# A change to a kernel

A Trainium2 kernel in raw Bass. Each change is traced through the code before it is run; then its result is given, and at the end why.

## The inputs

From the reference program:

~~~python
D_MODEL = 1024
BATCH = 1
SEQ = 256
DEPTH = 2
DEC_BATCH = 8
DEC_SEQ = 1
PAST_LEN = 2048
PAGE_SIZE = 128
SSD_HEADS = 16
SSD_HEAD_DIM = 64
SSD_INNER = SSD_HEADS * SSD_HEAD_DIM
SSD_GROUPS = 2
SSD_STATE = 128
SSD_CONV_DIM = SSD_INNER + 2 * SSD_GROUPS * SSD_STATE
CONV_WIDTH = 4
CHUNK = 128
LRU_HEADS = 16
LRU_BLOCK = 64
LRU_WIDTH = LRU_HEADS * LRU_BLOCK
LRU_C = 8.0
MIX_WIDTH = SSD_INNER + LRU_WIDTH
IN_WIDTH = SSD_INNER + SSD_CONV_DIM + SSD_HEADS + 2 * LRU_WIDTH
D_FF = 2816
N_EXPERTS = 8
TOP_K = 2
D_FF_EXPERT = 3584
N_DENSE = (DEPTH + 1) // 2
N_MOE = DEPTH // 2
EPS = 1e-6
kernel_name = "hymba_ssd_rglru_moe_step"
~~~

The reference program's inputs, by name, type and shape:

~~~text
x_prompt: float32 [1, 256, 1024]
x_sample: float32 [8, 1, 1024]
state_ssd: float32 [2, 8, 16, 64, 128]
state_ssd_conv: float32 [2, 8, 3, 1536]
state_lru: float32 [2, 8, 1024]
state_lru_conv: float32 [2, 8, 3, 1024]
ln_mix: float32 [2, 1024]
w_in: float32 [2, 1024, 4624]
ssd_conv_w: float32 [2, 4, 1536]
ssd_conv_b: float32 [2, 1536]
ssd_dt_bias: float32 [2, 16]
ssd_A_log: float32 [2, 16]
ssd_D: float32 [2, 16]
ssd_norm: float32 [2, 1024]
lru_conv_w: float32 [2, 4, 1024]
lru_conv_b: float32 [2, 1024]
lru_w_a: float32 [2, 16, 64, 64]
lru_b_a: float32 [2, 1024]
lru_w_x: float32 [2, 16, 64, 64]
lru_b_x: float32 [2, 1024]
lru_lambda: float32 [2, 1024]
lru_norm: float32 [2, 1024]
w_out: float32 [2, 2048, 1024]
ln_ffn: float32 [2, 1024]
ffn_w_gate: float32 [1, 1024, 2816]
ffn_w_up: float32 [1, 1024, 2816]
ffn_w_down: float32 [1, 2816, 1024]
moe_w_router: float32 [1, 1024, 8]
moe_w_gate: float32 [1, 8, 1024, 3584]
moe_w_up: float32 [1, 8, 1024, 3584]
moe_w_down: float32 [1, 8, 3584, 1024]
ln_final: float32 [1024]
~~~

## The kernel

This version passes the check below. Parts that the changes do not touch are left out, as marked.

~~~python
from contextlib import ExitStack
import concourse.bass as bass
from concourse import mybir
P = 128
F32 = mybir.dt.float32
F32R = mybir.dt.float32r
I32 = mybir.dt.int32
ALU = mybir.AluOpType
ACT = mybir.ActivationFunctionType
AX = mybir.AxisListType
LAYERS = 2
D = 1024
KD = D // P
TP, NB = 256, 8
T = TP + NB
Q = 128
NC = TP // Q
HEADS, HD, GROUPS, NS = 16, 64, 2, 128
CW = 4
XBC = 1536 // P
XT = 1024 // P
# ... lines 22 to 37 left out
SP, PE, ACTE, DVE = (mybir.EngineType.SP, mybir.EngineType.PE, mybir.EngineType.Activation, mybir.EngineType.DVE)
PASSES = 3
JOBS = NE * PASSES
PA = dict(ln_mix=0, conv_w=8, conv_b=56, ssd_norm=68, lru_norm=76, ln_ffn=84, b_a=92, b_x=100, lam=108)
# ... lines 42 to 45 left out
class BankPlan:
    def __init__(self):
        self.count = [0] * 8
        self.where = {}
    def add(self, bank, *name):
        assert name not in self.where, name
        self.where[name] = (bank, self.count[bank])
        self.count[bank] += 1
BA, BB, BN, Q0, Q1, Q2, Q3, Q4 = range(8)
SCAL_TILE = 4
XL_FIRST = 3
LRU_GATES_AT = 2
LRU_EXP_AT = 3
LRU_MULT_AT = 7
SAM_AT_Z = {-1: 0, 1: 1, 3: 2, 5: 3, 7: 4}
SAM_AT_GATE = {1: 5, 3: 6, 4: 7}
DECAY_AT_Z = {0: 0, 2: 1, 4: 2, 6: 3, 8: 4}
# ... lines 63 to 68 stand in the diff
    def tile(*name):
        pl.add((BA, BB)[tiles[0] % 2], *name)
        tiles[0] += 1
    samples = [0] * LAYERS
    def sample(l):
        pl.add((BN, Q0)[samples[l] % 2], "sam", l, samples[l])
        samples[l] += 1
    for m in range(KD):
        tile("x", m)
    for i in range(4):
        pl.add(Q0 + i, "par", i)
    for l in range(LAYERS):
        pl.add(BN, "ln_mix", l)
# ... lines 82 to 84 left out
        for m in range(XT):
            tile("xl", l, m)
            if m == SCAL_TILE:
                pl.add(Q0, "scal", l)
        for c in range(NC):
            for h in range(2):
                pl.add(Q1 + 2 * c + h, "xtok", l, c, h)
        pl.add(BN, "btok", l)
        pl.add(Q0, "cb", l)
        for c in range(NC):
            for g in range(GROUPS):
                pl.add(Q1 + 2 * c + g, "state", l, c, g)
        for i in range(5):
            pl.add((Q1, Q2, Q3, Q4, BN)[i], "rows", l, i)
        for i in range(2):
            pl.add((BN, Q0)[i], "final", l, i)
        sample(l)
        for g in range(GROUPS):
            tile("inter", l, g)
        for m in range(XT):
            tile("z", l, m)
            pl.add(Q1 + m % 4, "cum", l, m)
# ... lines 107 to 111 left out
                    tile("gx", l, mt)
        for m in range(XT):
            tile("gate", l, m)
            if m in SAM_AT_GATE:
                sample(l)
            if m == INTRA_AT:
# ... lines 118 to 130 stand in the diff
        if l == 0:
            for m in range(FT):
                tile("fg", m)
                tile("fu", m)
            for m in range(KD):
                tile("fd", m)
    pl.add(Q0, "logits")
    for t in range(3):
        for h in range(2):
            pl.add(Q1 + (2 * t + h) % 4, "hntok", t, h)
            pl.add((BA, BB)[(tiles[0] + h) % 2], "xtokf", t, h)
    pl.add(Q0, "rank")
    for i in range(2):
        pl.add(Q3 + i, "gather", i)
    return pl, tiles[0]
PLAN, TILES = plan_fills()
def dense_units():
    units = []
    def proj(kind, w, l, col, m_tiles, k_parts, last):
        for m in range(0, m_tiles, 2):
            for k0, kn in k_parts:
                units.append((w, l, k0, kn, col + m * P, last(m + 1)))
    for l in range(LAYERS):
# ... lines 154 to 160 stand in the diff
                units.append(("ffn_w_up", 0, 0, KD, m * P, ("fu", m + 1)))
            proj("fd", "ffn_w_down", 0, 0, KD, [(0, 8), (8, 8), (16, 6)], lambda m: ("fd", m))
    return units
UNITS = dense_units()
def expert_stream():
    out = []
# ... lines 167 to 178 left out
def trunk(nc, a, o):
    with ExitStack() as ctx:
        def sb(name, shape, dt=F32):
            return ctx.enter_context(nc.sbuf_tensor(name, shape, dt))
        def sem(name):
            return ctx.enter_context(nc.semaphore(name))
# ... lines 185 to 187 left out
        mean_d = sb("mean_d", [P, P])
        mean_g = sb("mean_g", [P, P])
        causal = sb("causal", [P, P])
        before = sb("before", [P, P])
# ... lines 192 to 194 left out
        sam_bc = sb("sam_bc", [P, 2, 4 * P])
        eps = sb("eps", [P, 1])
        scratch1 = sb("scratch1", [P, 1])
        w_router = sb("w_router", [P, KD, NE])
# ... lines 199 to 206 left out
        rs = sb("rs", [P, 3, T])
# ... lines 208 to 217 left out
        ypart = sb("ypart", [P, XT, NB, 8])
        ysam = sb("ysam", [P, XT, NB])
# ... lines 220 to 222 left out
        arena = mixer_ctx.enter_context(nc.sbuf_tensor("arena", [P, 27200], F32))
# ... lines 224 to 242 left out
        seg = carve(HEADS, NC, Q)
        xc = carve(XBC, T)
# ... lines 245 to 247 left out
        ig = carve(XT, T)
# ... lines 249 to 252 left out
        ysz = carve(XT, T)
# ... lines 254 to 258 left out
        ygl = carve(XT, T)
        dtx = carve(NC, HEADS, HD)
        hrow = arena[:, at[0] - NC * HEADS * HD:at[0] - NC * HEADS * HD + XT * P]
# ... lines 262 to 264 left out
        ytok = carve(NC, HEADS, HD)
        r_at = at[0]
        rg = carve(XT, T)
# ... lines 268 to 271 left out
        th = carve(XT, T)
# ... lines 273 to 276 left out
        states = carve(2, XT, NS)
        htf = carve(HEADS * HD)
        prod = htf.rearrange("p (m n) -> p m n", n=NS)
# ... lines 280 to 358 left out
        mult_arg = sem("mult_arg")
        mult_ready = sem("mult_ready")
        h_ready = sem("h_ready")
        sdecay_ready = sem("sdecay_ready")
        st_new = sem("st_new")
# ... lines 364 to 369 stand in the diff
        mix_ready = sem("mix_ready")
        final_out = sem("final_out")
        rows_out = sem("rows_out")
        hrows_out = sem("hrows_out")
        copies_out = sem("copies_out")
# ... lines 375 to 378 left out
        z_ready = sem("z_ready")
        yssd_ready = sem("yssd_ready")
        ylru_ready = sem("ylru_ready")
# ... lines 382 to 409 left out
        w_view = {k: a[k].rearrange("l (k p) n -> l p k n", p=P)
                  for k in ("w_in", "w_out", "ffn_w_gate", "ffn_w_up", "ffn_w_down")}
# ... lines 412 to 414 left out
        def col(l, table, name, i=0):
            base = 0 if table is PA else PA_ROWS
            c = base + table[name] + i
            return par[:, l, c:c + 1]
# ... lines 419 to 423 left out
            return par[:, l, c0:c0 + 192].rearrange("p (b k m) -> p k m b", b=NB, k=3)[:, k]
        moe0 = PLAN.count
        G_BANK, U_BANK, T_BANK, S_BANK = BA, BB, BN, Q0
        Y_BANKS, X_BANKS = (Q1, Q2), (Q3, Q4)
        block = ctx.enter_context(nc.Block())
# ... lines 429 to 434 stand in the diff
            eng.dma_start(x_in[0:NB, 2, :], a["x_sample"].rearrange("b a d -> (b a) d")).then_inc(x_landed, 16)
            np_loads = 0
            def rows(view, tile, r0, n):
                nonlocal np_loads
                eng.dma_start(par_in[r0:r0 + n, tile, :], view).then_inc(par_landed, 16)
                np_loads += 1
            for l in range(LAYERS):
                one = lambda name: a[name][l].rearrange("(m p) -> m p", p=P)
                for name, src in (("ln_mix", "ln_mix"), ("conv_b", "ssd_conv_b"), ("ssd_norm", "ssd_norm"),
                                  ("lru_norm", "lru_norm"), ("ln_ffn", "ln_ffn"), ("b_a", "lru_b_a"),
                                  ("b_x", "lru_b_x"), ("lam", "lru_lambda")):
                    v = one(src)
                    rows(v, 7 * l, PA[name], v.shape[0])
                rows(a["ssd_conv_w"][l].rearrange("k (m p) -> (k m) p", p=P), 7 * l, PA["conv_w"], CW * XBC)
# ... lines 449 to 459 left out
        def _(sp):
            for i, (w, l, k0, kn, c, last) in enumerate(UNITS):
# ... lines 462 to 465 left out
                dst = wring[:, s, 0:kn * 256].rearrange("p (k n) -> p k n", k=kn)
                sp.dma_start(dst, w_view[w][l, :, k0:k0 + kn, c:c + 256]).then_inc(w_landed[s], 16)
            def load(slot, view, e, k0, kn, c, cn):
                dst = wring[:, slot, :].rearrange("p (k n) -> p k n", k=kn)
                src = view[bass.ds(e, 1), :, k0:k0 + kn, c:c + cn].rearrange("a p k n -> p (a k) n")
                sp.dma_start(dst, src).then_inc(w_landed[slot], 16)
# ... lines 472 to 494 left out
        def _(pool):
            for dst, name in ((dt_bias, "ssd_dt_bias"), (a_neg, "ssd_A_log"), (d_skip, "ssd_D")):
                pool.dma_start(dst[:, :], a[name].rearrange("l h -> h l"), allow_slow_non_contiguous=True).then_inc(heads_landed, 16)
# ... lines 498 to 505 left out
            for dst, src, op, fill_with, base, pattern, mult in (
# ... lines 507 to 511 left out
                nc.gpsimd.affine_select(out=dst, in_=src, compare_op=op, fill=fill_with, base=base,
                                        pattern=pattern, channel_multiplier=mult).then_inc(consts_ready, 1)
            nc.gpsimd.memset(mean_d[:, :], 1.0 / D).then_inc(consts_ready, 1)
# ... lines 515 to 519 left out
            def load_states(l, b):
                pool.dma_start(states[:, b % 2, :, :], st_view(a["state_ssd"], l, b)
                               ).then_inc(st_landed[b % 2], 16)
            for l in range(LAYERS):
# ... lines 524 to 544 left out
                pool.dma_start(conv_p[l, 0], crow[0:3, :]).then_inc(rows_out, 16)
                pool.dma_start(conv_s[l, :, 2, :], crow[3:11, :]).then_inc(rows_out, 16)
                pool.dma_start(lconv_p[l, 0], lrow[0:3, :]).then_inc(rows_out, 16)
                pool.dma_start(lconv_s[l, :, 2, :], lrow[3:11, :]).then_inc(rows_out, 16)
                for i in range(2):
                    b, n = fill("final", l, i)
# ... lines 551 to 574 stand in the diff
                for i in range(2):
                    b, n = fill("hrows", l, i)
                    pool.wait_ge(evac[b], n + 1)
                pool.dma_start(lru_p[l], hrow[0:1, :]).then_inc(hrows_out, 16)
                pool.dma_start(lru_s[l], hrow[1:9, :]).then_inc(hrows_out, 16)
            pool.wait_ge(hrows_out, LAYERS * 32)
# ... lines 581 to 598 left out
        def _(pe):
            def begin(*name):
                b, n = fill(*name)
                if n:
                    pe.wait_ge(evac[b], n)
                return bank[b]
            def done(ins, *name):
                ins.then_inc(full[fill(*name)[0]], 1)
            def evacuated(*name):
                b, n = fill(*name)
                pe.wait_ge(evac[b], n + 1)
            def mm(out, lhsT, rhs, start=True, stop=True):
                return nc.tensor.matmul(out, lhsT, rhs, start=start, stop=stop)
            def flip(out, in_):
                k = in_.shape[0]
                return nc.tensor.transpose(out, in_, ident[0:k, 0:k])
            def unit_landed(i):
                s = slot_of_unit(i)
                before_it = sum(slot_of_unit(x) == s for x in range(i))
# ... lines 618 to 639 left out
            def mean_square(name, weight, squares, ready):
                out = begin(*name)
                for i, s in enumerate(squares):
                    ready(i)
                    ins = mm(out[:, 0:T], weight, s, start=i == 0, stop=i == len(squares) - 1)
                done(ins, *name)
# ... lines 646 to 660 left out
            for l in range(LAYERS):
# ... lines 662 to 713 left out
                for i in range(5):
                    out = begin("rows", l, i)
                    src = raw if i < 3 else xlraw
                    for q in range(4):
                        m = 4 * i + q if i < 3 else 4 * (i - 3) + q
                        ins = flip(out[0:11, q * P:(q + 1) * P], src[:, m, TP:TP + 11])
                    done(ins, "rows", l, i)
                for i in range(2):
                    out = begin("final", l, i)
                    evacuated("state", l, 1, i)
                    for q in range(4):
                        ins = flip(out[:, q * P:(q + 1) * P], htf[:, (4 * i + q) * P:(4 * i + q + 1) * P])
                    done(ins, "final", l, i)
                spread_sample(l, 0)
                for g in range(GROUPS):
                    out = begin("inter", l, g)
                    evacuated("state", l, 0, g)
                    done(mm(out[:, :], xc[:, XT + 2 + g, Q:2 * Q], ht0[:, 512 * g:512 * g + 512]), "inter", l, g)
                for m in range(XT):
                    project(("z", l, m), l, m, "z", lambda k: hn[:, k], KD)
                    out = begin("cum", l, m)
                    for i in range(2):
                        h = 2 * m + i
                        ins = mm(out[:, i * TP:(i + 1) * TP], ident[0:HEADS, h:h + 1].to_broadcast([HEADS, P]),
                                 dts[:, CUM, 0:TP])
                    done(ins, "cum", l, m)
                    if m in SAM_AT_Z:
                        spread_sample(l, SAM_AT_Z[m])
                    if m == LRU_GATES_AT:
                        pe.wait_ge(conv_ready, 22 * l + 22)
                        pe.wait_ge(gatew_landed, 64 * (l + 1))
                        for mt in range(XT):
                            for i, kind in enumerate(("ga", "gx")):
                                out = begin(kind, l, mt)
                                done(mm(out[:, 0:T], gate_w[:, i, mt, :], xlc[:, mt, :]), kind, l, mt)
                for m in range(XT):
                    project(("gate", l, m), l, m, "gate", lambda k: hn[:, k], KD)
                    if m in SAM_AT_GATE:
                        spread_sample(l, SAM_AT_GATE[m])
                    if m == INTRA_AT:
                        for c in range(NC):
                            for g in range(GROUPS):
                                out = begin("intra", l, c, g)
                                pe.wait_ge(seg_done, 8 * l + 4 * g + 4)
                                for i in range(8):
# ... lines 759 to 787 stand in the diff
                if l == 0:
                    for m in range(FT):
                        project(("fg", m), 0, m, "fg", lambda k: hn[:, k], KD, normed(m == 0, 8))
                        project(("fu", m), 0, m, "fu", lambda k: hn[:, k], KD)
                    for m in range(KD):
                        project(("fd", m), 0, m, "fd", lambda k: hid[:, k], FT,
                                (lambda k: evacuated("fu", k)) if m == 0 else None)
            out = begin("logits")
            pe.wait_ge(hn_ready, 32)
            pe.wait_ge(heads_landed, 64)
            for t in range(3):
                n = P if t < 2 else NB
                for k in range(KD):
                    ins = mm(out[0:n, t * NE:(t + 1) * NE], hn[:, k, t * P:t * P + n], w_router[:, k, :],
                             start=k == 0, stop=k == KD - 1)
            done(ins, "logits")
            for t in range(3):
                n = P if t < 2 else NB
                for h in range(2):
                    for kind, src in (("hntok", hn), ("xtokf", xT)):
                        out = begin(kind, t, h)
                        for i in range(4):
                            ins = flip(out[0:n, i * P:(i + 1) * P], src[:, 4 * h + i, t * P:t * P + n])
                        done(ins, kind, t, h)
            out = begin("rank")
# ... lines 813 to 818 left out
            done(ins, "rank")
# ... lines 820 to 872 left out
            def job(j):
                for s in range(STEPS):
# ... lines 875 to 884 left out
                    if s > 0:
                        down(s - 1, j, STREAM.index(("d", s - 1, 0)), n - 1)
# ... lines 887 to 889 left out
                def ready(i):
# ... lines 891 to 893 left out
                gather(ready, lambda ins, i: ins.then_inc(full[X_BANKS[i]], 1))
                pe.wait_ge(selg_ready, j + 1)
                pe.wait_ge(evac[S_BANK], moe0[S_BANK] + j * SCATTERS + 6)
                for t in range(3):
                    n = P if t < 2 else NB
                    ins = flip(bank[S_BANK][:, t * P:t * P + n], sel_g[0:n, t, :])
                ins.then_inc(full[S_BANK], 1)
                down(STEPS - 1, j, STREAM.index(("d", STEPS - 1, 0)), j * STEPS + STEPS - 1)
# ... lines 902 to 915 left out
        def _(act):
            def filled(*name):
                b, n = fill(*name)
                act.wait_ge(full[b], n + 1)
                return bank[b]
            def evacd(ins, *name):
                ins.then_inc(evac[fill(*name)[0]], 1)
            def evacuated(*name):
                b, n = fill(*name)
                act.wait_ge(evac[b], n + 1)
            def f(out, in_, fn=ACT.Copy, **kw):
                return nc.scalar.activation(out, in_, fn, **kw)
            def rms(name, i):
                out = filled(*name)
# ... lines 930 to 936 stand in the diff
                    v = states[:, b % 2, mt, :]
                    ins = f(v, v, scale=hexp[:, mt, b:b + 1])
                ins.then_inc(sdecay_ready, 1)
            load_inputs(act)
            act.wait_ge(consts_ready, 8)
            for m in range(KD):
                evacuated("x", m)
                f(sq[:, m], xT[:, m], ACT.Square).then_inc(sq_ready, 1)
            for l in range(LAYERS):
                rms(("ln_mix", l), 0)
# ... lines 947 to 953 left out
                for m in range(XBC + 1):
                    if m < XBC:
                        evacd(f(raw[:, m, 3:], filled("xbc", l, m)[:, 0:T]), "xbc", l, m)
                    if m > 0:
                        act.wait_ge(conv_ready, 22 * l + m)
                        f(xc[:, m - 1, 0:TP], xc[:, m - 1, 0:TP], ACT.Silu).then_inc(xc_ready, 1)
                act.wait_ge(conv_ready, 22 * l + 13)
                f(xc[:, :, TP:T], xc[:, :, TP:T], ACT.Silu).then_inc(xc_ready, 1)
# ... lines 962 to 965 left out
                for m in range(XL_FIRST):
                    evacd(f(xlraw[:, m, 3:], filled("xl", l, m)[:, 0:T]), "xl", l, m)
                act.wait_ge(dt_ready, l + 1)
                for c in range(NC):
                    f(dts[:, DEC, c * Q:(c + 1) * Q], dts[:, CUM, c * Q:(c + 1) * Q], ACT.Exp, scale=-1.0,
                      bias=dts[:, CUM, (c + 1) * Q - 1:(c + 1) * Q])
                f(sdt[:, 0:NB], dts[:, DTA, TP:T], ACT.Exp)
                f(dts[:, 3, 0:1], dts[:, CUM, TP - 1:TP], ACT.Exp).then_inc(dec_ready, 1)
                for m in range(XL_FIRST, XT):
                    evacd(f(xlraw[:, m, 3:], filled("xl", l, m)[:, 0:T]), "xl", l, m)
                evacuated("scal", l)
                f(ecum[:, :], tok[:, 4, :], ACT.Exp).then_inc(ecum_ready, 1)
                evacd(f(btok.rearrange("p c g n -> p (c g n)"), filled("btok", l)[:, :]), "btok", l)
                for g in range(GROUPS):
                    evacd(f(ht0[:, 512 * g:512 * g + 512], filled("state", l, 0, g)[:, :]), "state", l, 0, g)
                for i in range(5):
                    out = filled("rows", l, i)
                    dst = crow[0:11, 512 * i:512 * i + 512] if i < 3 else lrow[0:11, 512 * (i - 3):512 * (i - 3) + 512]
                    evacd(f(dst, out[0:11, :]), "rows", l, i)
                for i in range(2):
                    evacd(f(stf[:, 4 * i:4 * i + 4, :].rearrange("p m n -> p (m n)"), filled("final", l, i)[:, :]),
                          "final", l, i)
                for m in range(XT + 1):
                    if m < XT:
                        evacd(f(ysz[:, m, :], filled("z", l, m)[:, 0:T]), "z", l, m)
                    if m > 0:
                        evacuated("cum", l, m - 1)
                        f(seg[:, 2 * m - 2:2 * m], seg[:, 2 * m - 2:2 * m], ACT.Exp).then_inc(segexp_ready, 1)
                    if m in DECAY_AT_Z:
                        start_sample(l, DECAY_AT_Z[m])
                    if m == LRU_GATES_AT:
                        act.wait_ge(rows_out, 64 * (l + 1))
                        act.wait_ge(final_out, 16 * (l + 1))
                        for mt in range(XT):
                            evacd(f(rg[:, mt, :], filled("ga", l, mt)[:, 0:T], ACT.Sigmoid, bias=col(l, PA, "b_a", mt)),
                                  "ga", l, mt)
                            evacd(f(ig[:, mt, :], filled("gx", l, mt)[:, 0:T], ACT.Sigmoid, bias=col(l, PA, "b_x", mt)),
                                  "gx", l, mt)
                        for i in range(2):
                            evacuated(("ga", "gx")[i], l, XT - 1)
                    if 0 <= m - LRU_EXP_AT < XT // 2:
                        pair = (2 * (m - LRU_EXP_AT), 2 * (m - LRU_EXP_AT) + 1)
                        for mt in pair:
# ... lines 1009 to 1014 stand in the diff
                        start_sample(l, DECAY_AT_GATE[m])
                    if m == INTRA_AT:
                        act.wait_ge(mult_arg, l + 1)
                        f(th[:, :, :], th[:, :, :], ACT.Sqrt).then_inc(mult_ready, 1)
# ... lines 1019 to 1037 stand in the diff
                rms(("ln_ffn", l), 0)
                if l == 0:
                    for m in range(FT):
                        evacd(f(silu_t[:, m % 2, :], filled("fg", m)[:, 0:T], ACT.Silu), "fg", m)
                    for m in range(KD):
                        evacuated("fd", m)
                        f(sq[:, m], xT[:, m], ACT.Square).then_inc(sq_ready, 1)
            def high_part(i):
                return f(xg_hi[:, i], bank[X_BANKS[i]][:, :]).then_inc(xg_hi_ready, 1)
            for t in range(3):
                n = P if t < 2 else NB
                for h in range(2):
                    evacd(f(acc[0:n, t, 512 * h:512 * h + 512], filled("xtokf", t, h)[0:n, :]), "xtokf", t, h)
# ... lines 1051 to 1055 left out
            def used(j, p):
# ... lines 1057 to 1062 left out
                elif mat == "d":
# ... lines 1064 to 1073 left out
            def job(j, first_split=0):
                for p in range(PER_JOB + SPLITS):
# ... lines 1076 to 1084 left out
                    if (mat, h) == ("g", 1):
# ... lines 1086 to 1088 left out
                        f(act_g[:, s % 2, :], bank[G_BANK][:, :], ACT.Silu).then_inc(evac[G_BANK], 1)
# ... lines 1090 to 1112 left out
            for t in range(3):
                n = P if t < 2 else NB
                act.wait_ge(acc_done, 2 * t + 2)
                f(square_t[0:n, :], acc[0:n, t, :], ACT.Square, accum_out=ssum[0:n, t:t + 1]).then_inc(act_step, 1)
# ... lines 1117 to 1120 left out
        def _(dve):
            steps = [0]
            V = nc.vector
            def link(ins):
                steps[0] += 1
                ins.then_inc(dve_step, 1)
                dve.wait_ge(dve_step, steps[0])
            def filled(*name):
                b, n = fill(*name)
                dve.wait_ge(full[b], n + 1)
                return bank[b]
            def evacd(ins, *name):
                ins.then_inc(evac[fill(*name)[0]], 1)
            def evacuated(*name):
                b, n = fill(*name)
                dve.wait_ge(evac[b], n + 1)
            def stt(out, in0, scalar, in1, op0=ALU.mult, op1=ALU.add):
                return V.scalar_tensor_tensor(out=out, in0=in0, scalar=scalar, in1=in1, op0=op0, op1=op1)
            def tt(out, in0, in1, op):
                return V.tensor_tensor(out, in0, in1, op)
            def over(ap, *shape):
                return ap.unsqueeze(len(ap.shape)).broadcast_to(list(ap.shape) + list(shape))
            def softplus_tail(u, w, lw):
                link(V.tensor_scalar(w, w, -1.0, TINY, ALU.add, ALU.add))
                link(V.reciprocal(w, w))
                link(stt(lw, lw, TINY, w, ALU.add, ALU.mult))
# ... lines 1147 to 1149 left out
            for m in range(KD):
                evacd(V.tensor_copy(xT[:, m, :], filled("x", m)[:, 0:T]), "x", m)
            for g in range(4):
                out = filled("par", g)
                for i in range(4 * g, min(4 * g + 4, 14)):
                    l, r = i // 7, par_rows(i)
                    c0 = sum(par_rows(x) for x in range(i % 7))
                    ins = V.tensor_copy(par[:, l, c0:c0 + r], out[:, (i % 4) * P:(i % 4) * P + r])
                evacd(ins, "par", g)
                evacuated("par", g)
            def normed(name, l, gain):
                evacuated(*name)
                link(V.reciprocal(rs[:, 0, :], rs[:, 0, :]))
                for k in range(KD):
                    stt(hn[:, k, :], xT[:, k, :], col(l, PA, gain, k), rs[:, 0, :], ALU.mult, ALU.mult
                        ).then_inc(hn_ready, 1)
            def conv(l, src, dst, table, w, b, tiles, m):
                link(V.tensor_scalar(dst[:, m, 0:TP], src[:, m, 0:TP], col(l, table, w, m), col(l, table, b, m),
                                     ALU.mult, ALU.add))
                for k in range(1, CW):
                    ins = stt(dst[:, m, 0:TP], src[:, m, k:k + TP], col(l, table, w, k * tiles + m), dst[:, m, 0:TP])
# ... lines 1171 to 1173 left out
            def conv_sample(l, src, dst, table, w, b, tiles, state):
                c0 = (0 if table is PA else PA_ROWS)
                cols = lambda name, i: par[:, l, c0 + table[name] + i:c0 + table[name] + i + tiles]
                t0, t1 = cs_t[:, 0, 0:tiles, :], cs_t[:, 1, 0:tiles, :]
                link(tt(t0, state(l, 0), over(cols(w, 0), NB), ALU.mult))
                for k in range(1, CW):
                    x = state(l, k) if k < CW - 1 else src[:, :, 3 + TP:3 + T]
                    link(tt(t1, x, over(cols(w, k * tiles), NB), ALU.mult))
                    link(tt(t0, t0, t1, ALU.add))
                tt(dst[:, :, TP:T], t0, over(cols(b, 0), NB), ALU.add).then_inc(conv_ready, 1)
            def state(l, b):
                dve.wait_ge(sdecay_ready, 8 * l + b + 1)
                st = states[:, b % 2]
                for m in range(XT):
# ... lines 1188 to 1193 stand in the diff
                    lam = par[:, :, PA["lam"]:PA["lam"] + XT]
                    dve.wait_ge(lam_step, 1)
                    link(V.tensor_scalar(a_neg[:, :], a_neg[:, :], -1.0, None, ALU.mult))
                    stt(lam_t[:, 0], lam, -1.0, lam, ALU.mult, ALU.min).then_inc(lam_step, 1)
                    dve.wait_ge(lam_step, 3)
                    V.tensor_scalar(lam_t[:, 2], lam_t[:, 1], 1.0, None, ALU.add).then_inc(lam_step, 1)
# ... lines 1200 to 1207 left out
                for m in range(XBC):
                    evacuated("xbc", l, m)
                    conv(l, raw, xc, PA, "conv_w", "conv_b", XBC, m)
                conv_sample(l, raw, xc, PA, "conv_w", "conv_b", XBC, ssd_state_cols)
                out = filled("dt", l)
                evacd(V.tensor_scalar(dts[:, 0, :], out[0:HEADS, 0:T], dt_bias[:, l:l + 1], None, ALU.add), "dt", l)
                evacuated("dt", l)
                stt(dts[:, 1, :], dts[:, 0, :], -1.0, dts[:, 0, :], ALU.mult, ALU.min).then_inc(dt_arg, 1)
# ... lines 1216 to 1219 left out
                link(stt(dts[:, DT, :], dts[:, 0, :], 0.0, dts[:, 3, :], ALU.max, ALU.add))
                link(V.tensor_scalar(dts[:, DTA, :], dts[:, DT, :], a_neg[:, l:l + 1], None, ALU.mult))
                for c in range(NC):
                    ins = V.tensor_tensor_scan(dts[:, CUM, c * Q:(c + 1) * Q], ones[0:HEADS, :],
                                               dts[:, DTA, c * Q:(c + 1) * Q], 0.0, ALU.mult, ALU.add)
                ins.then_inc(dt_ready, 1)
                V.tensor_copy(sdt[:, NB:2 * NB], dts[:, DT, TP:T])
# ... lines 1227 to 1229 left out
                for m in range(XT):
                    if m == XL_FIRST:
                        dve.wait_ge(dec_ready, l + 1)
                        tt(dts[:, WDEC, 0:TP], dts[:, DT, 0:TP], dts[:, DEC, 0:TP], ALU.mult)
# ... lines 1234 to 1252 left out
                out = filled("cb", l)[:, :].rearrange("p (i t) -> p i t", t=Q)
                evacd(tt(cbm.rearrange("p c g t -> p (c g) t"), out,
                         causal[:, :].unsqueeze(1).broadcast_to([P, 4, Q]), ALU.mult), "cb", l)
                for g in range(GROUPS):
                    evacuated("state", l, 0, g)
                    hs = slice(512 * g, 512 * g + 512)
                    link(tt(htf[:, hs].rearrange("p (h d) -> p h d", d=HD), ht0[:, hs].rearrange("p (h d) -> p h d", d=HD),
                            over(tok[:, 6, 8 * g:8 * g + 8], HD), ALU.mult))
                    out = filled("state", l, 1, g)
                    evacd(tt(htf[:, hs], htf[:, hs], out[:, :], ALU.add), "state", l, 1, g)
                dve.wait_ge(ecum_ready, l + 1)
                for g in range(GROUPS):
                    out = filled("inter", l, g)[:, :].rearrange("p (h d) -> p h d", d=HD)
                    evacd(tt(ytok[:, 1, 8 * g:8 * g + 8, :], out, over(ecum[:, 8 * g:8 * g + 8], HD), ALU.mult),
                          "inter", l, g)
                for m in range(XT + 1):
                    if m < XT:
                        out = filled("cum", l, m)
                        for i in range(2):
                            h = 2 * m + i
                            for c in range(NC):
                                ins = V.tensor_scalar(seg[:, h, c, :], out[:, i * TP + c * Q:i * TP + (c + 1) * Q],
                                                      tok[:, 3 * c + 1, h:h + 1], 0.0, ALU.subtract, ALU.min)
                        evacd(ins, "cum", l, m)
                    if m > 0:
                        dve.wait_ge(segexp_ready, 8 * l + m)
                        g = (m - 1) // 4
                        v = seg[:, 2 * m - 2:2 * m]
                        tt(v, v, cbm[:, :, g, :].unsqueeze(1).broadcast_to([P, 2, NC, Q]), ALU.mult
                           ).then_inc(seg_done, 1)
                    if m in STATE_AT_Z:
                        state(l, STATE_AT_Z[m])
                    if m == LRU_MULT_AT:
                        dve.wait_ge(lru_exp, XT * (l + 1))
                        for m0, m1_ in ((0, 3), (3, 6), (6, 8)):
                            n = (m1_ - m0) * T
                            flat = lambda x: x[:, m0:m1_, :].rearrange("p m t -> p (m t)")
                            tmp = rs.rearrange("p m t -> p (m t)")[:, 0:n]
                            link(tt(tmp, flat(rg), flat(rg), ALU.mult))
                            ins = stt(flat(th), tmp, 1.0, flat(th), ALU.add, ALU.mult)
                            if m1_ < XT:
                                link(ins)
                        ins.then_inc(mult_arg, 1)
# ... lines 1296 to 1306 stand in the diff
                for m in range(XT):
# ... lines 1308 to 1316 stand in the diff
                        m = 2 * i + q
# ... lines 1318 to 1344 stand in the diff
                if l == 0:
                    for m in range(FT):
                        evacuated("fg", m)
                        evacd(tt(hid[:, m, :], silu_t[:, m % 2, :], filled("fu", m)[:, 0:T], ALU.mult), "fu", m)
                    for m in range(KD):
                        evacd(tt(xT[:, m, :], xT[:, m, :], filled("fd", m)[:, 0:T], ALU.add), "fd", m)
# ... lines 1351 to 1353 left out
            evacd(V.tensor_copy(logit[0:NB, 2, :], out[0:NB, 2 * NE:3 * NE]), "logits")
            evacuated("logits")
            for t in range(3):
                l_f = logit[:, t, :].unsqueeze(1).broadcast_to([P, NE, NE])
# ... lines 1358 to 1361 left out
            low = low_index[:, :, :].unsqueeze(1).broadcast_to([P, 3, NE, NE])
            link(tt(cmp_b[:, :, :, :], cmp_b[:, :, :, :], low, ALU.mult))
            link(tt(cmp_a[:, :, :, :], cmp_a[:, :, :, :], cmp_b[:, :, :, :], ALU.add))
            link(V.reduce_sum(picked[:, :, :], cmp_a[:, :, :, :], AX.X))
            link(V.tensor_scalar(picked[:, :, :], picked[:, :, :], float(1.5), None, ALU.is_lt))
            tt(picked[:, :, :], picked[:, :, :], over(valid[:, :], NE), ALU.mult).then_inc(picks_ready, 1)
            link(V.reduce_max(m1[:, :], logit[:, :, :], AX.X))
            tt(ex[:, :, :], logit[:, :, :], over(m1[:, :], NE), ALU.subtract).then_inc(max_ready, 1)
            for t in range(3):
                n = P if t < 2 else NB
                for h in range(2):
                    evacd(V.tensor_copy(hntok[0:n, t, 512 * h:512 * h + 512], filled("hntok", t, h)[0:n, :]),
# ... lines 1374 to 1377 left out
            link(V.reduce_sum(gsum[:, :], gates[:, :, :], AX.X))
            link(V.tensor_scalar(gsum[:, :], gsum[:, :], TINY, None, ALU.max))
            link(V.reciprocal(gsum[:, :], gsum[:, :]))
            link(tt(gates[:, :, :], gates[:, :, :], over(gsum[:, :], NE), ALU.mult))
            out = filled("rank")
            link(V.reduce_max(most[:, 0:1], out[:, 3 * NE:4 * NE], AX.X))
            evacd(V.tensor_copy(position[:, :, :], out[:, 0:3 * NE].rearrange("p (t e) -> p t e", e=NE)), "rank")
            evacuated("rank")
# ... lines 1386 to 1496 left out
    arrays, ins, outs = {}, {}, []
# ... lines 1498 to 1500 left out
        ins[name] = nc.dram_tensor(f"in_{name}", v.shape, mybir.dt.from_np(v.dtype), kind="ExternalInput").ap()
# ... lines 1502 to 1506 left out
~~~

## The check

Each version is built for the chip and then run in the instruction-level simulator with its race detector on. The run must end, and the outputs must be finite and agree with the reference within bounds. A version can fail by a data race, a semaphore race, a deadlock, NaN or inf, wrong values, a read of memory that it has not written, or a refusal by the build. The simulator fills memory that was never written with NaN and refuses most reads of bytes that still belong to an earlier tile. The race detector takes semaphore waits and drains, with what follows from them, as order. Queue order serves between TensorE's matmuls and transposes, except in the row-tile case below; on another engine it does not order a compute instruction's write after an earlier compute instruction's read, whatever the distance. It also counts as data races, when nothing orders them, two engines on one PSUM bank and 32-partition quadrant, reads included; two matmuls from different row tiles of one tiling mode into one bank and quadrant; and two Pool instructions in which different Q7 cores both read or both write the same 16 partitions, the cores being counted from each operand's start partition. A wait on an engine's compute instruction covers its earlier compute instructions. Most reads of SBUF or PSUM bytes last written under another tensor's name are refused, padding included.

## Change 1, to the kernel above

~~~diff
--- before.py
+++ after.py
@@ -63,6 +63,10 @@
 DECAY_AT_GATE = {2: 5, 4: 6, 5: 7}
 STATE_AT_Z = {1: 0, 3: 1, 5: 2, 7: 3}
 INTRA_AT = 1
+YT_AT = 3
+HROWS_AT = 5
+LRU_EARLY = 6
+BY_VECTOR = (5, 7)
 def plan_fills():
     pl = BankPlan()
     tiles = [0]
@@ -118,13 +122,15 @@
                 for c in range(NC):
                     for g in range(GROUPS):
                         pl.add(Q1 + 2 * c + g, "intra", l, c, g)
-        for i in range(4):
-            pl.add(Q1 + i, "yT", l, i)
+            if m == YT_AT:
+                for i in range(4):
+                    pl.add(Q1 + i, "yT", l, i)
+            if m == HROWS_AT:
+                for i in range(2):
+                    pl.add(Q2 + i, "hrows", l, i)
+        pl.add(Q1, "lru_norm", l)
         for g in range(GROUPS):
             pl.add((BN, Q0)[g], "ssd_norm", l, g)
-        pl.add(Q1, "lru_norm", l)
-        for i in range(2):
-            pl.add(Q2 + i, "hrows", l, i)
         for m in range(KD):
             tile("out", l, m)
         pl.add(BN, "ln_ffn", l)
@@ -154,7 +160,7 @@
         whole = [(0, KD)]
         for kind, col, n in (("xbc", COL_XBC, XBC), ("xl", COL_XL, XT), ("z", COL_Z, XT), ("gate", COL_GATE, XT)):
             proj(kind, "w_in", l, col, n, whole, lambda m, kind=kind, l=l: (kind, l, m))
-        proj("out", "w_out", l, 0, KD, [(0, 8), (8, 8)], lambda m, l=l: ("out", l, m))
+        proj("out", "w_out", l, 0, KD, [(8, 8), (0, 8)], lambda m, l=l: ("out", l, m))
         if l == 0:
             for m in range(0, FT, 2):
                 units.append(("ffn_w_gate", 0, 0, KD, m * P, ("fg", m + 1)))
@@ -364,6 +370,7 @@
         ysam_ready = sem("ysam_ready")
         half_done = sem("half_done")
         prod_ready = sem("prod_ready")
+        vprod_ready = sem("vprod_ready")
         ysq_ready = sem("ysq_ready")
         lsq_ready = sem("lsq_ready")
         nrm_ready = sem("nrm_ready")
@@ -429,6 +436,13 @@
         def slot_of_unit(i):
             return (i - len(UNITS)) % RING
         landed0 = [sum(slot_of_unit(i) == s for i in range(len(UNITS))) for s in range(RING)]
+        def c_read(eng, l, b):
+            if b in BY_VECTOR:
+                eng.wait_ge(vprod_ready, len(BY_VECTOR) * l + BY_VECTOR.index(b) + 1)
+            else:
+                eng.wait_ge(prod_ready, by_pool(l, b))
+        def by_pool(l, b):
+            return (NB - len(BY_VECTOR)) * l + sum(x not in BY_VECTOR for x in range(b + 1))
         def load_inputs(eng):
             eng.dma_start(x_in[:, 0:2, :], a["x_prompt"].rearrange("a (t p) d -> p (a t) d", p=P)
                            ).then_inc(x_landed, 16)
@@ -551,24 +565,27 @@
                     pool.wait_ge(evac[b], n + 1)
                 pool.dma_start(ssd_p[l, 0].rearrange("(m b) p n -> (b p) m n", b=2), stf[:, :, :]
                                ).then_inc(final_out, 16)
-                halves = 24 * l
+                halves = 18 * l
                 for b in range(NB):
                     st = states[:, b % 2]
                     pool.wait_ge(st_new, 8 * l + b + 1)
                     pool.dma_start(st_view(ssd_s, l, b), st).then_inc(st_stored[b % 2], 16)
-                    c_all = sam_bc[:, b % 2, 2 * P:].rearrange("p (g n) -> p g n", g=GROUPS)
-                    nc.gpsimd.tensor_tensor(
-                        prod.rearrange("p (g m) n -> p g m n", g=GROUPS), st.rearrange("p (g m) n -> p g m n", g=GROUPS),
-                        c_all.unsqueeze(2).broadcast_to([P, GROUPS, 4, NS]), ALU.mult).then_inc(prod_ready, 1)
-                    pool.wait_ge(prod_ready, 8 * l + b + 1)
-                    for w in (64, 32, 16):
-                        nc.gpsimd.tensor_tensor(prod[:, :, 0:w], prod[:, :, 0:w], prod[:, :, w:2 * w], ALU.add
-                                                ).then_inc(half_done, 1)
-                        halves += 1
-                        pool.wait_ge(half_done, halves)
-                    nc.gpsimd.tensor_tensor(ypart[:, :, b, :], prod[:, :, 0:8], prod[:, :, 8:16], ALU.add
-                                            ).then_inc(ysam_ready, 1)
-                    pool.wait_ge(ysam_ready, 8 * l + b + 1)
+                    if b not in BY_VECTOR:
+                        c_all = sam_bc[:, b % 2, 2 * P:].rearrange("p (g n) -> p g n", g=GROUPS)
+                        nc.gpsimd.tensor_tensor(
+                            prod.rearrange("p (g m) n -> p g m n", g=GROUPS), st.rearrange("p (g m) n -> p g m n", g=GROUPS),
+                            c_all.unsqueeze(2).broadcast_to([P, GROUPS, 4, NS]), ALU.mult).then_inc(prod_ready, 1)
+                        c_read(pool, l, b)
+                        for w in (64, 32, 16):
+                            nc.gpsimd.tensor_tensor(prod[:, :, 0:w], prod[:, :, 0:w], prod[:, :, w:2 * w], ALU.add
+                                                    ).then_inc(half_done, 1)
+                            halves += 1
+                            pool.wait_ge(half_done, halves)
+                        nc.gpsimd.tensor_tensor(ypart[:, :, b, :], prod[:, :, 0:8], prod[:, :, 8:16], ALU.add
+                                                ).then_inc(ysam_ready, 1)
+                        pool.wait_ge(ysam_ready, by_pool(l, b))
+                    else:
+                        c_read(pool, l, b)
                     if b + 2 < NB:
                         pool.wait_ge(st_stored[b % 2], 64 * l + 16 * (b // 2 + 1))
                         load_states(l, b + 2)
@@ -759,29 +776,32 @@
                                     h = 8 * g + i
                                     ins = mm(out[:, i * HD:(i + 1) * HD], seg[:, h, c, :], dtx[:, c, h, :])
                                 done(ins, "intra", l, c, g)
-                for c in range(NC):
-                    for g in range(GROUPS):
-                        evacuated("intra", l, c, g)
-                for i in range(4):
-                    out = begin("yT", l, i)
-                    for mm_ in range(2):
+                    if m == YT_AT:
                         for c in range(NC):
-                            h = 2 * (2 * i + mm_)
-                            ins = flip(out[:, mm_ * TP + c * Q:mm_ * TP + (c + 1) * Q], ytok[:, c, h:h + 2, :])
-                    done(ins, "yT", l, i)
+                            for g in range(GROUPS):
+                                evacuated("intra", l, c, g)
+                        for i in range(4):
+                            out = begin("yT", l, i)
+                            for mm_ in range(2):
+                                for c in range(NC):
+                                    h = 2 * (2 * i + mm_)
+                                    ins = flip(out[:, mm_ * TP + c * Q:mm_ * TP + (c + 1) * Q], ytok[:, c, h:h + 2, :])
+                            done(ins, "yT", l, i)
+                    if m == HROWS_AT:
+                        pe.wait_ge(h_ready, l + 1)
+                        for i in range(2):
+                            out = begin("hrows", l, i)
+                            for q in range(4):
+                                ins = flip(out[0:9, q * P:(q + 1) * P], th[:, 4 * i + q, TP - 1:T])
+                            done(ins, "hrows", l, i)
+                mean_square(("lru_norm", l), mean_d[:, :], [rg[:, m] for m in range(XT)],
+                            lambda i: pe.wait_ge(lsq_ready, 2 * l + 1 + (i >= LRU_EARLY)))
                 for g in range(GROUPS):
                     mean_square(("ssd_norm", l, g), mean_g[:, :], [xc[:, 4 * g + i] for i in range(4)],
-                                lambda i: pe.wait_ge(ysq_ready, l + 1))
-                mean_square(("lru_norm", l), mean_d[:, :], [rg[:, m] for m in range(XT)],
-                            lambda i: pe.wait_ge(lsq_ready, l + 1))
-                for i in range(2):
-                    out = begin("hrows", l, i)
-                    for q in range(4):
-                        ins = flip(out[0:9, q * P:(q + 1) * P], th[:, 4 * i + q, TP - 1:T])
-                    done(ins, "hrows", l, i)
+                                lambda i: pe.wait_ge(ysq_ready, 2 * l + 2))
                 for m in range(KD):
                     project(("out", l, m), l, m, "out",
-                            lambda k: ysz[:, k] if k < XT else ygl[:, k - XT], 2 * XT,
+                            lambda k: ygl[:, k] if k < XT else ysz[:, k - XT], 2 * XT,
                             (lambda k: pe.wait_ge(mix_ready, 16 * l + k + 1)) if m == 0 else None)
                 mean_square(("ln_ffn", l), mean_d[:, :], [sq[:, m] for m in range(KD)],
                             lambda i: pe.wait_ge(sq_ready, 16 * l + 8 + i + 1))
@@ -930,7 +950,7 @@
                 evacd(f(rs[:, i, :], out[:, 0:T], ACT.Sqrt, bias=eps[:, :]), *name)
             def start_sample(l, b):
                 if 8 * l + b >= 2:
-                    act.wait_ge(prod_ready, 8 * l + b - 1)
+                    c_read(act, l, b - 2) if b >= 2 else c_read(act, l - 1, b + 6)
                 evacd(f(sam_bc[:, b % 2, :], filled("sam", l, b)[:, :]), "sam", l, b)
                 act.wait_ge(st_landed[b % 2], 16 * (4 * l + b // 2 + 1))
                 for mt in range(XT):
@@ -1009,6 +1029,9 @@
                             f(th[:, mt, :], rg[:, mt, :], ACT.Tanh, scale=ndecay8[:, l, mt:mt + 1])
                         for mt in pair:
                             f(rg[:, mt, :], rg[:, mt, :], ACT.Exp, scale=decay8[:, l, mt:mt + 1]).then_inc(lru_exp, 1)
+                for i in range(2):
+                    evacuated("z", l, XT - 1 - i)
+                f(ysz[:, :, :], ysz[:, :, :], ACT.Silu).then_inc(z_ready, 1)
                 for m in range(XT):
                     evacd(f(ygl[:, m, :], filled("gate", l, m)[:, 0:T], ACT.Gelu_apprx_tanh), "gate", l, m)
                     if m in DECAY_AT_GATE:
@@ -1019,19 +1042,20 @@
                         for g in range(GROUPS):
                             evacd(f(ytok[:, 0, 8 * g:8 * g + 8, :].rearrange("p h d -> p (h d)"),
                                     filled("intra", l, 0, g)[:, :]), "intra", l, 0, g)
-                for i in range(2):
-                    evacuated("z", l, XT - 1 - i)
-                f(ysz[:, :, :], ysz[:, :, :], ACT.Silu).then_inc(z_ready, 1)
-                act.wait_ge(yssd_ready, l + 1)
-                f(xc[:, 0:XT, :], ysz[:, :, :], ACT.Square).then_inc(ysq_ready, 1)
-                act.wait_ge(ylru_ready, l + 1)
-                f(rg[:, :, :], ygl[:, :, :], ACT.Square).then_inc(lsq_ready, 1)
+                    if m == HROWS_AT:
+                        for i in range(2):
+                            out = filled("hrows", l, i)
+                            evacd(f(hrow[0:9, 512 * i:512 * i + 512], out[0:9, :]), "hrows", l, i)
+                def squares(dst, src, ready, count, done_):
+                    act.wait_ge(ready, count)
+                    f(dst, src, ACT.Square).then_inc(done_, 1)
+                squares(rg[:, 0:LRU_EARLY, :], ygl[:, 0:LRU_EARLY, :], ylru_ready, 2 * l + 1, lsq_ready)
+                squares(rg[:, LRU_EARLY:, :], ygl[:, LRU_EARLY:, :], ylru_ready, 2 * l + 2, lsq_ready)
+                squares(xc[:, 0:XT, 0:TP], ysz[:, :, 0:TP], yssd_ready, 2 * l + 1, ysq_ready)
+                squares(xc[:, 0:XT, TP:T], ysz[:, :, TP:T], yssd_ready, 2 * l + 2, ysq_ready)
+                rms(("lru_norm", l), 2)
                 for g in range(GROUPS):
                     rms(("ssd_norm", l, g), g)
-                rms(("lru_norm", l), 2)
-                for i in range(2):
-                    out = filled("hrows", l, i)
-                    evacd(f(hrow[0:9, 512 * i:512 * i + 512], out[0:9, :]), "hrows", l, i)
                 for m in range(KD):
                     evacuated("out", l, m)
                     f(sq[:, m], xT[:, m], ACT.Square).then_inc(sq_ready, 1)
@@ -1188,6 +1212,15 @@
                     g = m // 4
                     ins = stt(st[:, m, :], sam_bc[:, b % 2, g * P:(g + 1) * P], sdx[:, m, b:b + 1], st[:, m, :])
                 ins.then_inc(st_new, 1)
+            def read_state(l, b):
+                dve.wait_ge(st_new, 8 * l + b + 1)
+                scratch = seg.rearrange("p h c t -> p (h c t)")[:, 0:XT * NS]
+                c_all = sam_bc[:, b % 2, 2 * P:].rearrange("p (g n) -> p g n", g=GROUPS)
+                tt(scratch.rearrange("p (g m n) -> p g m n", g=GROUPS, n=NS),
+                   states[:, b % 2].rearrange("p (g m) n -> p g m n", g=GROUPS),
+                   c_all.unsqueeze(2).broadcast_to([P, GROUPS, 4, NS]), ALU.mult).then_inc(vprod_ready, 1)
+                c_read(dve, l, b)
+                link(V.reduce_sum(ysam[:, :, b:b + 1], scratch.rearrange("p (m n) -> p m n", n=NS), AX.X))
             for l in range(LAYERS):
                 normed(("ln_mix", l), l, "ln_mix")
                 if l == 0:
@@ -1296,11 +1329,6 @@
                 dve.wait_ge(mult_arg, l + 1)
                 link(tt(ig[:, :, :], ig[:, :, :], xlc[:, :, :], ALU.mult))
                 state(l, 4)
-                for g in range(GROUPS):
-                    evacuated("inter", l, g)
-                    out = filled("intra", l, 1, g)[:, :].rearrange("p (h d) -> p h d", d=HD)
-                    v = ytok[:, 1, 8 * g:8 * g + 8, :]
-                    evacd(tt(v, v, out, ALU.add), "intra", l, 1, g)
                 dve.wait_ge(mult_ready, l + 1)
                 link(V.memset(th[:, :, 0:1], 1.0))
                 link(tt(ig[:, :, :], ig[:, :, :], th[:, :, :], ALU.mult))
@@ -1308,9 +1336,15 @@
                     V.tensor_tensor_scan(th[:, m, 0:TP], rg[:, m, 0:TP], ig[:, m, 0:TP], 0.0, ALU.mult, ALU.add)
                 h0 = par[:, l, PA_ROWS + PB["h0"]:PA_ROWS + PB["h0"] + 64].rearrange("p (b m) -> p m b", b=NB)
                 link(tt(th[:, :, TP:T], rg[:, :, TP:T], h0, ALU.mult))
-                link(tt(th[:, :, TP:T], th[:, :, TP:T], ig[:, :, TP:T], ALU.add))
-                for b in (5, 6, 7):
-                    state(l, b)
+                tt(th[:, :, TP:T], th[:, :, TP:T], ig[:, :, TP:T], ALU.add).then_inc(h_ready, 1)
+                for g in range(GROUPS):
+                    evacuated("inter", l, g)
+                    out = filled("intra", l, 1, g)[:, :].rearrange("p (h d) -> p h d", d=HD)
+                    v = ytok[:, 1, 8 * g:8 * g + 8, :]
+                    evacd(tt(v, v, out, ALU.add), "intra", l, 1, g)
+                state(l, 5)
+                read_state(l, 5)
+                state(l, 6)
                 for i in range(4):
                     out = filled("yT", l, i)
                     for q in range(2):
@@ -1318,27 +1352,38 @@
                         ins = stt(xc[:, m, 0:TP], xc[:, m, 0:TP], hexp[:, m, 2 * NB:2 * NB + 1],
                                   out[:, q * TP:(q + 1) * TP])
                     evacd(ins, "yT", l, i)
+                for i in range(4):
+                    evacuated("yT", l, i)
+                dve.wait_ge(z_ready, l + 1)
+                tt(ysz[:, :, 0:TP], ysz[:, :, 0:TP], xc[:, 0:XT, 0:TP], ALU.mult).then_inc(yssd_ready, 1)
+                dve.wait_ge(h_ready, l + 1)
+                for i in range(2):
+                    evacuated("gate", l, LRU_EARLY - 1 - i)
+                tt(ygl[:, 0:LRU_EARLY, :], ygl[:, 0:LRU_EARLY, :], th[:, 0:LRU_EARLY, :], ALU.mult).then_inc(ylru_ready, 1)
+                state(l, 7)
+                read_state(l, 7)
+                for i in range(2):
+                    evacuated("gate", l, XT - 1 - i)
+                tt(ygl[:, LRU_EARLY:, :], ygl[:, LRU_EARLY:, :], th[:, LRU_EARLY:, :], ALU.mult).then_inc(ylru_ready, 1)
                 link(tt(xc[:, 0:XT, TP:T], xc[:, 0:XT, TP:T],
                         hexp[:, :, 2 * NB:2 * NB + 1].broadcast_to([P, XT, NB]), ALU.mult))
-                dve.wait_ge(ysam_ready, 8 * l + 8)
-                link(V.reduce_sum(ysam[:, :, :], ypart[:, :, :, :], AX.X))
+                dve.wait_ge(ysam_ready, 6 * (l + 1))
+                for b0, b1 in ((0, 5), (6, 7)):
+                    ins = V.reduce_sum(ysam[:, :, b0:b1], ypart[:, :, b0:b1, :], AX.X)
+                link(ins)
                 link(tt(xc[:, 0:XT, TP:T], xc[:, 0:XT, TP:T], ysam[:, :, :], ALU.add))
-                dve.wait_ge(z_ready, l + 1)
-                tt(ysz[:, :, :], ysz[:, :, :], xc[:, 0:XT, :], ALU.mult).then_inc(yssd_ready, 1)
-                for i in range(2):
-                    evacuated("gate", l, XT - 1 - i)
-                tt(ygl[:, :, :], ygl[:, :, :], th[:, :, :], ALU.mult).then_inc(ylru_ready, 1)
-                for g in range(GROUPS):
-                    evacuated("ssd_norm", l, g)
-                link(V.reciprocal(rs[:, 0:2, :], rs[:, 0:2, :]))
-                for m in range(XT):
-                    stt(ysz[:, m, :], ysz[:, m, :], col(l, PA, "ssd_norm", m), rs[:, m // 4, :], ALU.mult, ALU.mult
-                        ).then_inc(mix_ready, 1)
+                tt(ysz[:, :, TP:T], ysz[:, :, TP:T], xc[:, 0:XT, TP:T], ALU.mult).then_inc(yssd_ready, 1)
                 evacuated("lru_norm", l)
                 link(V.reciprocal(rs[:, 2, :], rs[:, 2, :]))
                 for m in range(XT):
                     stt(ygl[:, m, :], ygl[:, m, :], col(l, PA, "lru_norm", m), rs[:, 2, :], ALU.mult, ALU.mult
                         ).then_inc(mix_ready, 1)
+                for g in range(GROUPS):
+                    evacuated("ssd_norm", l, g)
+                    link(V.reciprocal(rs[:, g, :], rs[:, g, :]))
+                    for m in range(4 * g, 4 * g + 4):
+                        stt(ysz[:, m, :], ysz[:, m, :], col(l, PA, "ssd_norm", m), rs[:, g, :], ALU.mult, ALU.mult
+                            ).then_inc(mix_ready, 1)
                 for m in range(KD):
                     evacd(tt(xT[:, m, :], xT[:, m, :], filled("out", l, m)[:, 0:T], ALU.add), "out", l, m)
                 normed(("ln_ffn", l), l, "ln_ffn")
~~~

### Trace

1. The diff, in order.
- Constants: YT_AT=3, HROWS_AT=5, LRU_EARLY=6, BY_VECTOR=(5,7).
- Plan: yT (Q1..Q4) moves to gate 3, hrows (Q2,Q3) to gate 5, and lru_norm (Q1) precedes ssd_norm (BN,Q0).
- UNITS: the w_out k parts swap to (8,8),(0,8).
- Semaphores: vprod_ready is new, and c_read and by_pool are added.
- Pool: samples 5 and 7 do no product, and counts become 6 per layer.
- PE: yT and hrows sit in the gate loop, hrows waits h_ready, norms are swapped, and rhs is ygl then ysz.
- ACT: start_sample uses c_read, Silu of ysz precedes the gates, hrows is evacuated at gate 5, and squares come in four parts.
- DVE: read_state uses seg as scratch, the intra addition moves, and the ysz and ygl products are split.

2. Plan against PE order. At gate 1 intra fills Q1..Q4. At gate 3 `spread_sample` comes first, then yT 0..3. At gate 5 hrows fills Q2,Q3. Then lru_norm fills Q1, and ssd_norm fills BN and Q0. PE begins in that same order. Per bank the order is Q1: intra(0,0), yT0, lru_norm; Q2: intra(0,1), yT1, hrows0; Q3: intra(1,0), yT2, hrows1; Q4: intra(1,1), yT3. Each `begin` waits for the previous evacuation, so no count can be met by another fill's increment.

3. Pool counts. `by_pool(l,b)` gives 6l+1..6l+5 for b=0..4 and 6l+6 for b=6. Pool increments prod_ready and ysam_ready once for each of these. halves starts at 18l, which is 6 samples times 3. DVE waits `ysam_ready, 6*(l+1)`, which equals the total. vprod_ready is 2l+1 for b=5 and 2l+2 for b=7, one increment per read_state. These agree.

4. Can a state slot or sam_bc slot be overwritten while Vector reads it? At b=5 Pool executes `c_read(pool, l, b)`, i.e. vprod_ready 2l+1, before load_states(l,7) into slot 1. It also waits for the store. At b=7 it waits 2l+2 before leaving the layer. ACT for b=7 waits c_read(l,5), for (l+1,0) it waits c_read(l,6)=6l+6, and for (l+1,1) it waits c_read(l,7)=2l+2. For l=0, b=0,1 the guard skips the wait. Both halves of sam_bc are covered, since the B half is read by DVE before st_new. Closed.

5. Is seg free when read_state writes `seg...[:, 0:XT * NS]`? That is 1024 of 4096 elements, heads 0..3. PE reads them in the intra matmuls. DVE first passes `filled("intra", l, 1, g)` for g=0,1. The last of these is PE's last seg read. PE had waited seg_done 8l+8, so Vector's own seg multiplies and ACT's Exp are ordered too. Those waits precede `read_state(l, 5)`. The second use, at b=7, follows a linked reduce_sum. Between product and reduction stands `c_read(dve, l, b)`, closing the read after write. The arena's earlier carves are left out. Of the buffers live after intra, xc, ysz, ygl, dtx, ytok and states are already in use while seg is live, so they cannot share its bytes in the passing version; th and rg too are written in the z loop.

6. Operand legality. Scratch, states and c_all are all [P,2,4,128] fp32 in SBUF at partition 0, so the differing-quadrant hazard of two SBUF inputs does not arise. The reduction takes [P,8,128] to ysam[:, :, b:b+1], 8 elements per partition. The kept trailing 1 resembles `reduce_max(most[:, 0:1], out[:, ...])`, which has a 2-D input and a kept column. The element counts agree.

7. Who writes ysam? Columns 5 and 7 come from read_state, both linked. Columns 0..4 and 6 come from `for b0, b1 in ((0, 5), (6, 7))`. ypart columns 5 and 7 are never written, and never read. `link(ins)` waits on the second reduction, which covers the first. Closed.

8. hrows and th. The last th write is `tt(th[:, :, TP:T], ...).then_inc(h_ready, 1)`. It follows the scans, and a wait on it covers them. PE waits l+1 and DVE waits l+1 before reading th. h_ready existed before, and the printed lines show no other increment. ACT writes hrow, the first 1024 elements of dtx, after `filled("hrows", l, i)`; PE's dtx reads in intra precede those flips. Closed.

9. Deadlock across gates 1 to 5. ACT gate 1 waits mult_arg, given by DVE in its z loop, and gives mult_ready. DVE then scans, gives h_ready, waits intra(1,g) from PE gate 1, and runs state 5 (ACT gate 2, sam at PE gate 1). vprod_ready reaches 2l+1. state 6 needs ACT gate 4, whose sam comes at PE gate 3, before YT, and whose c_read is Pool's sample 4, already possible. PE's yT at gate 3 needs intra evacuated by ACT gate 1 and DVE; both come first. PE gate 4 needs gate 2's tile evacuated and, for sam 7, sam 5 evacuated, which ACT gate 2 gives.

10. PE gate 5 then waits evac of yT1, which DVE gives after state 6 and `filled("yT")`. ACT gate 4's inputs are issued before PE blocks there: sam 6 and the gate 4 tile. ACT gate 5 finds tile 5 filled, start_sample 7 finds vprod_ready 2l+1, sam 7 was spread at PE gate 4, and the load of state 7 follows Pool's b=5 step. Then ACT takes hrows. DVE's early ygl product needs gates 4 and 5 evacuated, before state 7. It does not need gate 6. No cycle.

11. ysz and xc. Silu now waits ACT's own evacuations of z 7 and z 6 (both tile banks), so all eight tiles are written. DVE waits z_ready l+1 and all four yT evacuations before the 0:TP product. ACT then squares xc[0:8, 0:TP] while DVE works on TP:T; bytes differ. The TP:T square waits yssd_ready 2l+2, after the linked sample sum.

12. Square counts. ylru_ready and yssd_ready each rise twice per layer; so do lsq_ready and ysq_ready. PE waits lsq 2l+1 for i<6 and 2l+2 for i=6,7, and ysq 2l+2 for all ssd tiles. ACT overwrites rg[:, 0:6] after ylru 2l+1, which covers DVE's scans reading rg.

13. In-place gains. DVE waits `evacuated("lru_norm", l)` before rewriting ygl. That wait follows PE, which follows ACT's squares, which follow both products. `evacuated("ssd_norm", l, 0)` follows ysq 2l+2, so ysz is free and complete. Each rs row is reciprocated with a link before use. Closed.

14. Output projection. mix_ready now counts ygl 0..7 then ysz 0..7; PE's rhs uses ygl[:, k] for k<8 and waits 16l+k+1. The weight unit loaded first holds k tiles 8..15 of w_out, the LRU half. The pairing is right if project takes units in list order with k counted from 0; its body is left out. The rhs lambda and the unit order were changed consistently.

15. Weighing. No fault is found in the printed lines. The riskiest new access is Vector's scratch write over seg, closed by `filled("intra", l, 1, g)` ahead of read_state(l, 5). What remains is confined to omitted lines: project, arena carving and any other use of the renumbered counts. The forecast is a pass.

Verdict before the run: it passes the check (chance of passing: 83 in 100).

### Result

The version passed the check.

## Why change 1 passed

A near version failed with a data race:

~~~text
RaceCondition: Single-core race (core 0)
WRITE(arena) without proper synchronization with prior op READ(arena) which is DVE instruction #312, but this WRITE is only synchronized with DVE instructions through #311. The current op is SDMA packets on SWDGE queue 0 (qPoolDynamic) engines 0,1,2,3,4,5,6,7,8,9,10,11,12,13,14,15 (#40 on engine 0).
Prior Instruction I-7835 : DVE TensorTensor wait:S[st_new]>=8 out=[dt.float32@arena_set:[[27200, 128], [1, 1024]]] in=[dt.float32@arena_set+25080:[[27200, 128], [1, 1024]], dt.float32@sam_bc_set+768:[[1024, 128], [128, 2], [0, 4], [1, 128]]] op=AluOpType.mult  update:S[vprod_ready]++1
[cut]
~~~

From that version to this one:

~~~diff
--- before.py
+++ after.py
@@ -585,5 +585,5 @@
                                                 ).then_inc(ysam_ready, 1)
                         pool.wait_ge(ysam_ready, by_pool(l, b))
-                    elif b + 2 < NB:
+                    else:
                         c_read(pool, l, b)
                     if b + 2 < NB:
~~~

Moving samples 5 and 7 to Vector takes their reads of `states` off Pool. Pool used to wait for its own product before it reloaded a slot. Now Vector's product in `read_state` reads the slot, and only `vprod_ready` tells Pool that this read is over. The risky case is b=7, the last sample of a layer. Nothing is reloaded inside the layer, but slot 1 is loaded again for the next one.

This version has a plain `else:` with `c_read(pool, l, b)`, so Pool waits for `vprod_ready` 2l+2 at b=7.

The near version had `elif b + 2 < NB:`. That is true at b=5 and false at b=7, since 9 < 8 fails, so the wait was skipped. Its message fits. The prior read is a DVE TensorTensor with `wait:S[st_new]>=8` and `S[vprod_ready]++1`, which is `read_state(0, 7)`. It is DVE #312, while the write on qPoolDynamic is ordered only through #311, likely the update that raised `st_new` to 8. The write is likely layer 1's load into slot 1; its call is in left-out lines.

The rule comes from the message and the check: a DMA write into bytes that another engine reads needs a wait that covers that read. `st_new` covers the update before it and Vector's earlier compute instructions, not the read after it.

On a chip. No chip run of this version is shown, and a pass in the simulator leaves that open.

The trace in hindsight. Step 4 decided it: it put Pool's wait at 2l+2 "before leaving the layer", which is exactly what the near version lacked. Step 15 ranked the seg scratch as the riskiest access, while the near run shows the slot-1 reload breaking. Step 5 leaned on left-out arena carving and step 14 on the left-out body of `project`; step 6 argued the reduction's shape from a resemblance. The pass settles these three for the simulator only.

To carry over. When a read of a double-buffered slot moves to another engine, check that the queue reloading the slot waits for that read for every sample, including the last of a layer, whose slot is reloaded only in the next layer.
